# A change to a kernel

A Trainium2 kernel in raw Bass. Each change is traced through the code before it is run; then its result is given, and at the end why.

## The inputs

From the reference program:

~~~python
D_MODEL = 1024
BATCH = 1
SEQ = 256
DEPTH = 1
GRID_W = 64
CTX_LEN = 256
N_MIXERS = 4
N_MOD = 6
EPS = 1e-6
FFN_HIDDEN = -(-8 * D_MODEL // (3 * 256)) * 256
GLA_HEADS = 4
GLA_QK = D_MODEL // 2
GLA_VD = D_MODEL
GLA_DK = GLA_QK // GLA_HEADS
GLA_DV = GLA_VD // GLA_HEADS
GLA_RANK = 16
GLA_GATE_NORM = 16.0
GLA_CHUNK = 64
GLA_IN = 2 * GLA_QK + GLA_VD + D_MODEL + 2 * GLA_RANK
HY_SHORT = 3
HY_BANDS = 16
HY_EMB = 1 + 2 * HY_BANDS
HY_FILTER_DIM = 64
HY_DECAY_TARGET = 1e-2
HY_FAST_DECAY = 0.3
HY_SLOW_DECAY = 1.5
ML_HEADS = 4
ML_INNER = 2 * D_MODEL
ML_DH = ML_INNER // ML_HEADS
ML_BLOCK = 4
ML_NBLOCKS = ML_INNER // ML_BLOCK
ML_CONV = 3
ML_CHUNK = 64
S5_GROUP = 16
S5_GROUPS = D_MODEL // S5_GROUP
S5_STATE = 64
S5_DT_MIN = 1e-3
S5_DT_MAX = 1e-1
N_GLA = (DEPTH + 3) // N_MIXERS
N_HY = (DEPTH + 2) // N_MIXERS
N_ML = (DEPTH + 1) // N_MIXERS
N_S5 = DEPTH // N_MIXERS
CHUNK = 64
A_HEADS = 8
A_DK = 128
A_DV = 128
A_CONV = 4
A_W = A_HEADS * A_DV
B_HEADS = 16
def setup_inputs(seed=0):
    out = dict(first_inputs(seed))
    for name, value in second_inputs(seed + 1).items():
        if name != "x":
            out[name + "_2"] = value
    return out
def setup_inputs(seed=0):
    import zlib
    import numpy as np
    out = dict(_drawn_inputs(seed))
    spreads = {}
    factors = {'gla_norm_g': 5.529,
     'b_ada_2': 3.086,
     'b_gate_2': 8.0,
     'a_log_2': 5.908,
     'norm_a_2': 8.0,
     'rel_bias_2': 5.005,
     'ln1_b_2': 2.781,
     'b_conv_ffn_2': 7.932,
     'ln2_b_2': 2.849}
    for name, (base, spread) in spreads.items():
        noise = np.random.default_rng([zlib.crc32(name.encode()), seed]).standard_normal(out[name].shape)
        drawn = base * np.exp(spread * noise) if base else spread * noise
        out[name] = jnp.asarray(drawn.astype(out[name].dtype))
    for name, factor in factors.items():
        out[name] = (out[name] * factor).astype(out[name].dtype)
    return out
~~~

## The kernel

This version passes the check below. Parts that the changes do not touch are left out, as marked.

~~~python
from contextlib import ExitStack
import concourse.bass as bass
from concourse import mybir
import numpy as np
F32 = mybir.dt.float32
F32R = mybir.dt.float32r
I32 = mybir.dt.int32
ALU = mybir.AluOpType
ACT = mybir.ActivationFunctionType
AX_X = mybir.AxisListType.X
P = 128
D = 1024
KT = D // P
T = 256
CHUNK = 64
HALF = 1024
NCH = T // CHUNK
FFN = 2816
FT = FFN // P
GH, GDK, GDV = 4, 128, 256
DH, DDK = 8, 128
BH, BDH = 16, 64
REL = 320
EPS_RMS, EPS_LN = 1e-6, 1e-5
# ... lines 25 to 48 stand in the diff
COL, NCOL = {}, 0
# ... lines 50 to 56 stand in the diff
SOLVE_COUNTS = {"at_ready": 1, "solve_masked": 1, "solve_copied": 9, "tt_ready": 5}
SOLVE_WAITS = [
    [("at_ready", 1)],
    [("solve_masked", 1)],
# ... lines 61 to 81 left out
def tended(step):
    order = [s for s in FILL if isinstance(s, tuple) and (isinstance(s[0], int) or s[0] == "head")]
    if step == ("head", 0):
        return FILL["delta_norm"]
    if step in order[1:]:
# ... lines 87 to 93 stand in the diff
            return scope.enter_context(nc.sbuf_tensor(name, shape, dt))
        signals = {}
        def S(name):
            if name not in signals:
                signals[name] = ctx.enter_context(nc.semaphore(name))
            return signals[name]
        PB = ctx.enter_context(nc.psum_tensor("panel_banks", [P, TURNS, 512], F32))
        MB = ctx.enter_context(nc.psum_tensor("work_banks", [P, 4, 512], F32))
        raw = sb("raw", [P, RAW, HALF])
        whi = sb("w_hi", [P, PARTS, HALF], F32R)
        wlo = sb("w_lo", [P, PARTS, HALF], F32R)
        xt = sb("x_t", [P, KT, T])
        cols = sb("columns", [P, NCOL])
# ... lines 107 to 113 stand in the diff
        m16 = masks[:, 1, :]
        d32 = masks[:, 2, :]
        d64 = masks[:, 3, :]
        modc = sb("mod_cols", [P, 48, 2])
        mod2 = sb("mod2_cols", [P, 48])
        cact = sb("c_act", [P, 2, 8])
        sc_a = sb("scale_a", [P, 2, 8])
# ... lines 121 to 127 stand in the diff
        w_ba = sb("w_beta_a", [P, KT, 16])
        hrow = sb("head_rows", [DH, 2])
        def col(name, i=0, n=1):
            return cols[:, COL[name] + i:COL[name] + i + n]
        with ExitStack() as scope:
            hhi = sb("act_hi", [P, 16, T], F32R, scope)
            hlo = sb("act_lo", [P, 16, T], F32R, scope)
# ... lines 135 to 138 left out
        def arena(name, size, scope):
            tensor, at = sb(name, [P, size], F32, scope), [0]
            def take(*shape, at_=None):
                n = int(np.prod(shape))
                start = at[0] if at_ is None else at_
                if at_ is None:
                    at[0] += n
                assert start + n <= size, (name, start + n, size)
                names = "abcd"[:len(shape)]
                view = tensor[:, start:start + n]
                if len(shape) > 1:
                    view = view.rearrange(f"p ({' '.join(names)}) -> p {' '.join(names)}",
                                          **{k: v for k, v in zip(names, shape)})
                return view
# ... lines 153 to 155 left out
        with ExitStack() as scope:
            take = arena("gla_work", WORK, scope)
            g_q = take(GH, T)
            g_k = take(GH, 2 * T)
# ... lines 160 to 174 stand in the diff
            xc = take(KT, T, at_=e_at + 2048)
            sq1 = take(KT, 2 * T, at_=e_at + 4096)
            mod_rows = take(8, 256, at_=GH * T)[0:2]
            h1 = take(KT, 2 * T, at_=s_at)
            g_sq = take(GH, 2, T, at_=e_at + 2048)
            g_rs = take(GH, T, at_=e_at + 4096)
# ... lines 181 to 231 left out
        def _(sp):
            for u in range(2 * len(stream)):
                if u >= RAW:
                    kind, i = stream[(u - RAW) // 2]
                    sp.wait_ge(S(RELEASE[kind]), 2 * i + u % 2 + 1)
# ... lines 237 to 243 left out
        def _(pool):
            made = [0]
            def step(ins):
                made[0] += 1
                ins.then_inc(S("constants"), 1)
                pool.wait_ge(S("constants"), made[0])
            def keep(t, compare, base, pattern, cm, fill=0.0):
                step(pool.affine_select(out=t, in_=t, compare_op=compare, fill=fill, base=base,
                                        pattern=pattern, channel_multiplier=cm))
# ... lines 253 to 259 left out
            def make_masks(which):
                for t, base, pattern, cm, size in which:
                    step(pool.memset(t, 1.0))
                    same_block(t, size)
                    if pattern:
                        keep(t, ALU.is_ge, base, pattern, cm)
                    else:
# ... lines 267 to 273 stand in the diff
            step(pool.memset(wgp, 0.0))
            assert made[0] == CONSTANTS, made[0]
            for d in range(2):
# ... lines 277 to 284 stand in the diff
            assert made[0] == ALL_CONSTANTS, made[0]
            pool.wait_ge(S("qk_sums"), 2)
            pool.memset(sel, 1.0).then_inc(S("selectors"), 1)
            pool.wait_ge(S("selectors"), 1)
# ... lines 289 to 291 left out
        def _(pe):
            split = [0]
            turn = [0]
# ... lines 295 to 299 left out
            def take_turn():
                t = turn[0]
                turn[0] += 1
                if t >= TURNS:
                    pe.wait_ge(S("panel_evacuated"), t - TURNS + 1)
                return t % TURNS
            def three_pass(out_, weights, moving, start, stop):
                (a_hi, a_lo), (b_hi, b_lo) = weights, moving
                for p, (a, b) in enumerate(((a_hi, b_hi), (a_hi, b_lo), (a_lo, b_hi))):
                    ins = pe.matmul(out_, a, b, start=start and p == 0, stop=stop and p == 2,
                                    skip_group_check=True)
                return ins
            def quarter(j, h, m, b, x_unit, nf=1, ready=None):
# ... lines 313 to 320 left out
                if m:
                    ins.then_inc(S("multiplied"), 1)
# ... lines 323 to 336 left out
            def token_panel(j, x_unit, tiles):
                b = [take_turn() for _ in range(len(tiles) // 2)]
                for h in range(2):
                    open_half(j, h)
                    for n, tile in enumerate(tiles):
                        ins = token_quarter(j, h, n, b[n // 2], x_unit, tile)
                    ins.then_inc(S("multiplied"), 1)
            def row_product(a):
                if a >= TURNS:
                    pe.wait_ge(S("rows_read"), a - TURNS + 1)
# ... lines 347 to 364 left out
            pe.wait_ge(S("constants"), CONSTANTS)
# ... lines 366 to 380 left out
            ins.then_inc(S("glr_sum"), 1)
            pair = lambda k: 2 * k
# ... lines 383 to 387 left out
            for i in range(8):
                if i >= 3:
                    pe.wait_ge(S("gate_biased"), i - 2)
                pe.matmul(MB[:, i % 3, :], wgp[:, i * P:i * P + P], glr, start=True, stop=True)\
# ... lines 392 to 462 stand in the diff
                    ins = pe.matmul(MB[:, bank, 0:T], ones[:, 0:P], src[:, k, :], start=(k == 0),
                                    stop=(k == KT - 1))
                if r == 3:
                    ins.then_inc(S(signal), 1)
            single = lambda k: k
            turn[0] = first["gla_out"][1]
            pe.wait_ge(S("gla_read"), 4)
            for n in range(4):
# ... lines 471 to 477 stand in the diff
            for r in range(4):
                if r == 0:
                    pe.wait_ge(S("norm_factor"), 2)
# ... lines 481 to 484 left out
            def project_hidden(j, first_turn, name):
                turn[0] = first_turn
                banks = []
                for i in range(11):
                    for h in range(2):
# ... lines 490 to 499 left out
                        ins.then_inc(S("multiplied"), 1)
# ... lines 501 to 528 left out
            def fill(step):
                while filled[0] < FILL.get(step, 0):
# ... lines 531 to 537 left out
                    else:
                        ins = token_quarter(j + q // 4, q // 2 % 2, q % 2, held[0], single, (0, q % 2 * P))
                        if q % 2:
                            ins.then_inc(S("multiplied"), 1)
# ... lines 542 to 574 left out
            for t in range(2):
# ... lines 576 to 586 left out
                for p, (name, lhs, rhs) in enumerate(steps):
                    for sem, count in SOLVE_WAITS[p]:
                        pe.wait_ge(S(sem), count + t * SOLVE_COUNTS[sem])
                    bank = 2 * (p % 2)
# ... lines 591 to 611 left out
            for c in range(NCH):
                p0, t = CHUNK * (c % 2), c // 2
# ... lines 614 to 669 left out
            def band_out(h):
# ... lines 671 to 677 left out
                pe.matmul(o, bv[:, 0, vcols], bpt[:, h % 2, 0:T], start=False, stop=True,
                          skip_group_check=True).then_inc(S("band_out"), 1)
# ... lines 680 to 716 left out
        def _(act):
            def exp_table():
                act.preload_act_table_set("natural_log_exp_and_others")
# ... lines 720 to 728 left out
            def then(ins):
                steps[0] += 1
                ins.then_inc(S("act_step"), 1)
                act.wait_ge(S("act_step"), steps[0])
            def upper_half(v):
                while done[0] <= min(v, 2 * N_SPLIT - 1):
# ... lines 735 to 737 left out
                    if v_ >= PARTS:
                        act.wait_ge(S("multiplied"), v_ - PARTS + 1)
# ... lines 740 to 742 left out
            def upper_parts(j):
                upper_half(2 * j + 1)
            def product(j):
                upper_half(2 * j + 4)
                act.wait_ge(S("multiplied"), 2 * j + 2)
            def factor(out_, sums, n, which, name):
                then(act.activation(out_, sums, ACT.Ln, scale=1.0 / n, bias=eps[:, which:which + 1]))
                act.activation(out_, out_, ACT.Exp, scale=-0.5).then_inc(S(name), 1)
# ... lines 751 to 757 left out
            act.wait_ge(S("constants"), CONSTANTS)
# ... lines 759 to 761 left out
            for a in range(N_ROWS):
# ... lines 763 to 766 left out
                act.activation(mod_rows[:, a, :], PB[0:2, a % TURNS, 0:256], ACT.Copy).then_inc(S("rows_read"), 1)
# ... lines 768 to 772 left out
            for k in range(KT):
                for s in range(2):
                    act.wait_ge(S("h1_scaled"), 2 * k + s + 1)
                    o = h1[:, k, s * T:s * T + T]
                    ins = act.activation(o, o, ACT.Identity, bias=modc[:, k, s:s + 1])
                ins.then_inc(S("h1_ready"), 1)
                if k:
# ... lines 780 to 849 stand in the diff
                    if bias is None:
                        ins = act.activation(hhi[:, base + k, :], src(k), ACT.Copy)
                    else:
                        ins = act.activation(hhi[:, base + k, :], src(k), ACT.Identity, bias=bias(k))
                    ins.then_inc(S(done_name), 1)
            upper_tiles("gla_gated", lambda k: g_o[:, k // 2, k % 2, :], "gla_hi")
            def evacuate_scaled(b, r, scale):
                act.activation(sq2[:, 2 * r:2 * r + 2, :], pair(b), ACT.Square).then_inc(S("squares"), 1)
# ... lines 858 to 860 left out
                ins.then_inc(S("panel_evacuated"), 1)
            act.wait_ge(S("gains_ready"), 1)
            for i in range(4):
                if i < 2:
                    product(j)
                act.wait_ge(S("multiplied"), 2 * j + 2)
# ... lines 867 to 870 left out
            def flat(v):
                return v.rearrange("p a b -> p (a b)")
# ... lines 873 to 885 left out
            def hidden_upper(i, name):
                act.wait_ge(S(name), i + 1)
                act.activation(fhi[:, i, :], f_g[:, i % 2, :], ACT.Copy).then_inc(S("panel_evacuated"), 1)
            for i in range(22):
                product(j)
                act.activation(f_s[:, i % 2, :], bank()[:, 0:T], ACT.Silu).then_inc(S("hidden_silu"), 1)
# ... lines 892 to 900 left out
            act.wait_ge(S("multiplied"), 2 * j)
            banks = [bank() for _ in range(4)]
            for r in range(4):
                act.activation(sq2[:, 2 * r:2 * r + 2, :], pair(banks[r]), ACT.Square).then_inc(S("squares"), 1)
            act.wait_ge(S("gains_ready"), 2)
            for r in range(4):
                for m in range(2):
                    f = 2 * r + m
                    ins = act.activation(y1[:, f, :], banks[r][:, m * T:m * T + T], ACT.Identity,
                                         scale=gcol[:, f:f + 1])
                ins.then_inc(S("panel_evacuated"), 1)
# ... lines 912 to 921 left out
            act.activation(hrow[:, 0:1], hrow[:, 0:1], ACT.Exp).then_inc(S("rows_act"), 1)
            act.wait_ge(S("rows_ready"), 2)
            act.activation(hm[:, 3, :], hm[:, 5, :], ACT.Exp).then_inc(S("rows_act"), 1)
            for i in range(12):
                product(j)
                b = bank()
                for m in range(2):
                    ins = act.activation(cy[:, i % 2, m, :], b[:, m * T:m * T + T], ACT.Identity,
                                         scale=col("conv_a_2", 72 + 2 * i + m))
# ... lines 931 to 933 left out
                act.activation(qkv[:, 2 * i:2 * i + 2, :], cy[:, i % 2, :, :], ACT.Silu)\
                    .then_inc(S("panel_evacuated"), 1)
                j += 1
            for i in range(4):
                product(j)
                act.activation(zs[:, 2 * i:2 * i + 2, :], pair(bank()), ACT.Silu).then_inc(S("panel_evacuated"), 1)
                upper_parts(j + 2)
                if i < 2:
                    act.wait_ge(S("panel_evacuated"), first["z"][1])
# ... lines 943 to 946 left out
            def tend(step):
                while 2 * taken[0] + 2 <= tended(step):
                    g = taken[0]
                    upper_half(2 * j + g + PARTS)
                    if g % 2 and g < 24:
                        i = g // 2
                        act.wait_ge(S("multiplied"), 2 * j + g + 1)
# ... lines 954 to 1003 left out
            def evacuate_gates(i):
                act.wait_ge(S("multiplied"), 2 * (j + 12 + i) + 2)
                b = bank()
                for m in range(2):
                    ins = act.activation(ga[:, 2 * i + m, :], b[:, m * T:m * T + T], ACT.Identity,
                                         bias=col("b_gate_2", 2 * i + m))
# ... lines 1010 to 1059 left out
            for i in range(4):
                product(j)
                b = bank()
                for m in range(2):
                    f = 2 * i + m
                    ins = act.activation(y3[:, f, :], b[:, m * T:m * T + T], ACT.Identity,
                                         scale=mod2[:, 16 + f:17 + f])
# ... lines 1067 to 1069 left out
            def layer_norm(count, name, dst, done_name):
# ... lines 1071 to 1078 left out
                for k in range(KT):
                    act.wait_ge(S("ln_scaled"), 8 * (count - 1) + k + 1)
# ... lines 1081 to 1084 left out
            def h4_upper(k):
                act.wait_ge(S("h4_ready"), k + 1)
                act.activation(hhi[:, k, :], h2[:, k, :], ACT.Copy).then_inc(S("h4_hi"), 1)
# ... lines 1088 to 1090 left out
            for i in range(22):
                product(j)
                b = bank()
                for m in range(2):
                    ins = act.activation(f_u[:, i % 2, m, :], b[:, m * T:m * T + T], ACT.Identity,
                                         scale=col("conv_ffn_2", 88 + 22 * m + i),
                                         bias=col("b_conv_ffn_2", 22 * m + i))
# ... lines 1098 to 1109 left out
            act.wait_ge(S("multiplied"), 2 * j)
            for r in range(4):
                b = bank()
                for m in range(2):
                    f = 2 * r + m
                    ins = act.activation(y3[:, f, :], b[:, m * T:m * T + T], ACT.Identity,
                                         scale=mod2[:, 40 + f:41 + f])
                ins.then_inc(S("panel_evacuated"), 1)
            layer_norm(2, "ln2_b_2", f_out, "out_ready")
        @block.vector
        def _(dve):
            done = [0]
            steps = [0]
            def then(ins):
                steps[0] += 1
                ins.then_inc(S("dve_step"), 1)
                dve.wait_ge(S("dve_step"), steps[0])
# ... lines 1127 to 1135 left out
            def lower_parts(j):
                lower_half(2 * j + 1)
            def flat(v):
                return v.rearrange("p a b -> p (a b)")
            def lower(dst, full, upper, name):
                dve.tensor_tensor(dst, full, upper.bitcast(F32), ALU.subtract).then_inc(S(name), 1)
            def over_tokens(v, n=T):
                return v.unsqueeze(2).to_broadcast([v.shape[0], v.shape[1], n])
            def over_tiles(v, n):
                return v.unsqueeze(1).to_broadcast([v.shape[0], n, v.shape[1]])
            fed = [0]
            def accumulate(count=1):
                for _ in range(count):
                    n = fed[0]
                    fed[0] += 1
                    if n in (0, 16):
                        dve.wait_ge(S("c_wide"), 1 + n // 16)
                    for h in range(2):
                        u = 2 * place[("A", n)] + h
                        dst = modc[:, 16 + 2 * n + h, 0:1] if n < 16 else mod2[:, 2 * n - 32 + h:2 * n - 31 + h]
                        dve.wait_ge(S(f"landed{u % RAW}"), 16 * (u // RAW + 1))
                        dve.tensor_tensor_reduce(raw[:, u % RAW, :], raw[:, u % RAW, :], cwide[:], 1.0, 0.0,
                                                 ALU.mult, ALU.add, dst).then_inc(S("accumulated"), 1)
            dve.wait_ge(S("constants"), CONSTANTS)
# ... lines 1160 to 1173 left out
            for k in range(KT):
                for s in range(2):
                    dve.scalar_tensor_tensor(h1[:, k, s * T:s * T + T], (xt[:], xc)[s][:, k, :],
                                             sc_a[:, s, k:k + 1], rs[:, s * T:s * T + T], ALU.mult, ALU.mult)\
                        .then_inc(S("h1_scaled"), 1)
                if k >= 2:
                    h1_lower(k - 2)
            h1_lower(6)
# ... lines 1182 to 1259 stand in the diff
                    ins = dve.scalar_tensor_tensor(g_o[:, h, v, :], PB[:, h, v * T:v * T + T],
                                                   col("gla_norm_g", v), g_r[:, 2 * h + v, :], ALU.mult, ALU.mult)
                ins.then_inc(S("gla_read"), 1)
            dve.wait_ge(S("gla_read"), 4)
# ... lines 1264 to 1270 stand in the diff
                if bias is None:
                    ins = dve.tensor_tensor(lo, src, hi, ALU.subtract)
                else:
                    ins = dve.scalar_tensor_tensor(lo, src, bias, hi, ALU.add, ALU.subtract)
# ... lines 1275 to 1293 left out
            def add_normed(r):
                dve.wait_ge(S("dve_step"), steps[0])
                dve.tensor_tensor(group(xt, r), group(xt, r), group(y1, r), ALU.add).then_inc(S("x_new"), 1)
            def normed(count, r):
                if r == 0:
                    dve.wait_ge(S("norm_factor"), count)
# ... lines 1300 to 1304 left out
            dve.wait_ge(S("panel_evacuated"), 22)
# ... lines 1306 to 1315 left out
            def hidden_lower(i, evacuated, name):
                dve.wait_ge(S("panel_evacuated"), evacuated + i + 1)
# ... lines 1318 to 1345 left out
            dve.wait_ge(S("panel_evacuated"), first["qkv"][1])
            def make_h3(k):
# ... lines 1348 to 1351 left out
                dve.tensor_scalar(h3[:, k, :], xt[:, k, :], sc_a[:, 1, k:k + 1], mod2[:, k:k + 1],
                                  ALU.mult, ALU.add).then_inc(S("h3_ready"), 1)
# ... lines 1354 to 1369 left out
            dve.wait_ge(S("constants"), ALL_CONSTANTS)
# ... lines 1371 to 1643 left out
def kernel(**inputs):
# ... lines 1645 to 1647 left out
    laid = _lay_out(inputs)
    arrays, args = {}, []
    for name in _ARGS:
        v = laid[name]
        arrays[f"in_{name}"] = v
        args.append(nc.dram_tensor(f"in_{name}", v.shape, mybir.dt.from_np(v.dtype), kind="ExternalInput").ap())
    args.append(nc.dram_tensor("out_x", (P, KT, T), F32, kind="ExternalOutput").ap())
# ... lines 1655 to 1657 left out
~~~

## The check

Each version is built for the chip and then run in the instruction-level simulator with its race detector on. The run must end, and the outputs must be finite and agree with the reference within bounds. A version can fail by a data race, a semaphore race, a deadlock, NaN or inf, wrong values, a read of memory that it has not written, or a refusal by the build. The simulator fills memory that was never written with NaN and refuses most reads of bytes that still belong to an earlier tile.

## Change 1, to the kernel above

~~~diff
--- before.py
+++ after.py
@@ -25,24 +25,26 @@
 ALPHA = 2.0 ** 0.25
 NEG = -1e30
 RAW, PARTS, TURNS = 6, 4, 4
-LAYERS = [("mod_first", "R", 8), ("gla_k", "SAA", 2), ("gla_v", "SAA", 4), ("gla_q", "S", 2),
-          ("gla_r", "S", 4), ("gla_out", "SA", 4), ("ffn_in", "SA", 22),
+LAYERS = [("mod_first", "R", 8), ("gla_k", "S", 2), ("gla_q", "S", 2), ("gla_r", "S", 2), ("gla_r_rest", "SA", 2),
+          ("gla_v", "SAA", 4), ("mods", "A", 2), ("gla_out", "SA", 4), ("ffn_in", "SA", 22),
           ("ffn_out", "SA", 2), ("ffn_out_rest", "S", 9), ("qkv", "S", 12), ("z", "S", 4),
           ("band_q", "S", 4), ("band_k", "S", 4), ("band_v", "S", 4), ("gates", "S", 8),
           ("branch_a", "S", 4), ("branch_b", "S", 4), ("mix", "S", 4), ("up", "S", 22),
           ("down", "S", 11)]
+LAID = {"gla_k": 0, "gla_v": 2, "gla_q": 6, "gla_r": 8, "gla_r_rest": 10}
 def plan_stream():
-    stream, first, count_of = [], {}, {"S": 0, "R": 0, "A": 0}
+    laid, first, stream, count_of = [], {}, [], {"S": 0, "R": 0, "A": 0}
     turn = 0
     for layer, pattern, count in LAYERS:
         first[layer] = (count_of["S"], turn)
-        for _ in range(count):
+        for n in range(count):
             for kind in pattern:
+                laid.append((kind, LAID[layer] + n if kind == "S" and layer in LAID else count_of[kind]))
                 stream.append((kind, count_of[kind]))
                 count_of[kind] += 1
-        turn += {"gla_k": 2 * count, "gla_v": 2 * count, "mod_first": 0, "ffn_out": 4, "ffn_out_rest": 0, "band_v": 2 * count,
+        turn += {"gla_k": 2 * count, "gla_v": 2 * count, "mod_first": 0, "mods": 0, "ffn_out": 4, "ffn_out_rest": 0, "band_v": 2 * count,
                  "down": 4, "gates": count + BH // 4}.get(layer, count)
-    return stream, first
+    return laid, first, stream
 COLUMNS = [("c", 8), ("c_ctx", 8), ("mod_b", 48), ("norm_g", 32), ("gla_b_gate", 8), ("gla_norm_g", 2),
            ("b_ada_2", 48), ("b_gate_2", 16), ("conv_a_2", 96), ("norm_a_2", 1), ("ln1_g_2", 8), ("ln1_b_2", 8),
            ("ln2_g_2", 8), ("ln2_b_2", 8), ("conv_ffn_2", 132), ("b_conv_ffn_2", 44)]
@@ -50,7 +52,7 @@
 for _name, _n in COLUMNS:
     COL[_name] = NCOL
     NCOL += _n
-CONSTANTS, ALL_CONSTANTS = 15, 33
+CONSTANTS, GLA_CONSTANTS, ALL_CONSTANTS = 13, 19, 37
 N_SPLIT = sum(count * pattern.count("S") for _, pattern, count in LAYERS)
 N_ROWS = 8
 RELEASE = {"S": "parts_ready", "R": "row_product", "A": "accumulated"}
@@ -87,7 +89,7 @@
         return FILL[order[order.index(step) - 1]]
     return FILL.get(step, 0)
 def two_blocks(nc, panels, x, ctx_x, columns, c_rows, w_glr, w_gate, w_beta_a, head_rows, rel_bias, out):
-    stream, first = plan_stream()
+    _, first, stream = plan_stream()
     place = {entry: n for n, entry in enumerate(stream)}
     with ExitStack() as ctx:
         def sb(name, shape, dt=F32, scope=ctx):
@@ -107,7 +109,7 @@
         ident = sb("ident", [P, P])
         ones = sb("ones", [P, T])
         causal_t = sb("causal_t", [P, P])
-        causal_dn = sb("causal_dn", [P, P])
+        twice_diag = sb("twice_diag", [P, P])
         cwide = sb("c_wide", [P, D])
         masks = cwide[:].rearrange("p (a b) -> p a b", a=8)
         m16t = masks[:, 0, :]
@@ -121,7 +123,10 @@
         gcol = sb("gate_cols", [P, 8])
         rs = sb("rs", [P, 512])
         eps = sb("eps", [P, 4])
-        dec = sb("g_decay", [P, 8, NCH])
+        dec = sb("g_decay", [P, 8, 4])
+        ends = sb("g_ends", [P, 8])
+        above = rs[:, T:T + P]
+        below = rs[:, T + P:T + 2 * P]
         mod_flat = modc[:].rearrange("p a b -> p (a b)")
         gl_tok = mod_flat[:, 0:48].rearrange("p (a b c) -> p a b c", a=3, b=2)
         gl_end = mod_flat[:, 48:80].rearrange("p (a b) -> p a b", a=DH)
@@ -160,15 +165,18 @@
             g_v = take(4, D)
             g_r = take(KT, T)
             g_x = take(8, 2 * T)
-            g_kt = take(4, 8, P, at_=take.at[0] - 4096)
+            g_a = take(GH, 4, T, at_=take.at[0] - 4096)
             e_at = take.at[0]
-            g_e1 = take(8, T)
-            g_e2 = take(8, T)
-            g_e3 = take(8, 2 * T)
+            g_q1 = take(8, T)
+            g_k1 = take(8, T)
+            resets = take(8 * T, at_=e_at + 2048)
+            g_soft = take(8, 2 * T)
+            g_k3 = take(8, T, at_=e_at + 4096)
+            g_q3 = take(8, T, at_=e_at + 6144)
             s_at = take.at[0]
-            g_s = take(8, GDV)
-            g_sc = take(16, P)
-            g_o = take(GH, 2, T, at_=s_at)
+            g_q2 = take(2, GH, P)
+            g_k2 = take(2, GH, P)
+            g_o = take(GH, 2, T)
             wgp = take(8 * P, at_=e_at)[0:32, :]
             glr = take(2 * T, at_=e_at + 1024)[0:32, :]
             wgl = take(KT, 32, at_=e_at + 1536)
@@ -267,7 +275,9 @@
                         v = t.rearrange("p (b c) -> p b c", c=size)
                         keep(v, ALU.is_ge, -(size // 2), [[-size, P // size], [0, size]], 1)
                         keep(v, ALU.is_ge, size // 2 - 1, [[0, P // size], [-1, size]], 0)
-            make_masks([(causal_t[:], 0, [[1, P]], -1, 64), (causal_dn[:], 0, [[-1, P]], 1, 64)])
+            step(pool.memset(twice_diag[:], 1.0))
+            keep(twice_diag[:], ALU.not_equal, 0, [[-1, P]], 1, 2.0)
+            make_masks([(causal_t[:], 0, [[1, P]], -1, 64)])
             step(pool.memset(eps[:, 0:1], EPS_RMS))
             step(pool.memset(eps[:, 1:2], EPS_LN))
             step(pool.memset(eps[:, 2:3], 1.0))
@@ -277,8 +287,13 @@
                 pool.dma_start(wgp[16 * d:16 * d + 16, 512 * d:512 * d + 512], w_gate[d])\
                     .then_inc(S("gate_w_landed"), 16)
             pool.wait_ge(S("h1_lo"), KT)
-            pool.wait_ge(S("glr_sum"), 1)
-            pool.memset(g_sc, 0.0).then_inc(S("scores_zeroed"), 1)
+            step(pool.memset(resets, 1.0))
+            step(pool.memset(resets.rearrange("p (a b) -> p a b", b=T)[:, :, 0], 0.0))
+            step(pool.memset(above, 1.0))
+            keep(above, ALU.is_ge, -1, [[-1, P]], 1)
+            step(pool.memset(below, 1.0))
+            keep(below, ALU.is_ge, -1, [[1, P]], -1)
+            assert made[0] == GLA_CONSTANTS, made[0]
             pool.wait_ge(S("accumulated"), 80)
             make_masks([(m16t, -1, [[1, P]], -1, 16), (m16, -1, [[-1, P]], 1, 16),
                         (d32, 0, None, 0, 32), (d64, 0, None, 0, 64)])
@@ -392,71 +407,59 @@
                     .then_inc(S("gate_sum"), 1)
             panel(j, pair, 2)
             j += 1
-            for _ in range(4):
-                token_panel(j, pair, [(0, 0), (0, P), (1, 0), (1, P)])
-                j += 1
             for _ in range(6):
                 panel(j, pair)
                 j += 1
-            pe.wait_ge(S("gate_biased"), 8)
-            pe.wait_ge(S("keys_decayed"), 1)
-            for d in range(2):
-                for t in range(2):
+            for i in range(4):
+                if i == 3:
+                    pe.wait_ge(S("gate_biased"), 8)
+                    pe.wait_ge(S("ctx_keys"), 1)
                     for h in range(GH):
-                        ins = pe.matmul(MB[:, d * 2 + t, h * P:h * P + P], g_e2[:, d * 4 + h, t * P:t * P + P],
-                                        g_e1[:, d * 4 + h, t * P:t * P + P], start=True, stop=True)
-                    ins.then_inc(S("scores"), 1)
-            pe.wait_ge(S("end_keys"), 1)
-            for n in range(8):
-                t, half = (2, 3, 0, 1)[n // 2], n % 2
-                if n < 4:
-                    pe.wait_ge(S("scores_masked"), n + 1)
-                else:
-                    pe.wait_ge(S("keys_turned"), n - 3)
-                for i in range(4):
-                    ins = pe.transpose(MB[:, n % 4, i * P:i * P + P],
-                                       g_e3[:, half * 4 + i, t * P:t * P + P], ident[:])
-                ins.then_inc(S("keys_transposed"), 1)
+                        for t in range(2):
+                            for d in range(2):
+                                ins = pe.matmul(MB[:, h, t * T:t * T + T], g_k3[:, 4 * d + h, t * P:t * P + P],
+                                                g_q3[:, 4 * d + h, :], start=(d == 0), stop=(d == 1))
+                        ins.then_inc(S("ctx_scores"), 1)
+                token_panel(j, pair, [(0, 0), (0, P), (1, 0), (1, P)])
+                j += 1
+            pe.wait_ge(S("lat_keys"), 1)
+            for h in range(GH):
+                pe.wait_ge(S("ctx_weights"), h + 1)
+                for n, (key, query) in enumerate(((g_k1[:, h, 0:P], g_q1[:, h, 0:P]), (g_k2[:, 0, h, :], g_q2[:, 0, h, :]),
+                                                  (g_k2[:, 1, h, :], g_q2[:, 1, h, :]),
+                                                  (g_k1[:, 4 + h, P:T], g_q1[:, 4 + h, P:T]))):
+                    ins = pe.matmul(MB[:, h, n * P:n * P + P], key, query, start=True, stop=True)
+                ins.then_inc(S("lat_scores"), 1)
+            def values(h, tiles, last):
+                for v in range(2):
+                    for n in tiles:
+                        ins = pe.matmul(PB[:, h, v * T:v * T + T], g_v[:, n, h * GDV + v * P:h * GDV + v * P + P],
+                                        g_a[:, h, n, :], start=(n == 2 and v == 0), stop=(n == 1),
+                                        skip_group_check=True)
+                if last:
+                    ins.then_inc(S("gla_done"), 1)
             pe.wait_ge(S("panel_evacuated"), 18)
+            for h in (0, 1):
+                values(h, (2, 3), False)
+            for b, i0, t in ((0, 4, 0), (1, 0, 1)):
+                pe.wait_ge(S("lat_weights"), b + 1)
+                for h in range(GH):
+                    ins = pe.matmul(MB[:, b, h * P:h * P + P], g_k1[:, i0 + h, t * P:t * P + P],
+                                    g_q1[:, i0 + h, t * P:t * P + P], start=True, stop=True)
+                ins.then_inc(S("other_scores"), 1)
+            for h in (2, 3):
+                values(h, (2, 3), False)
+            pe.wait_ge(S("lat_weights"), GH)
+            pe.wait_ge(S("weights_ready"), 2)
             for h in range(GH):
-                begun = False
-                for t in range(2):
-                    for v in range(2):
-                        for d in range(2):
-                            pe.matmul(PB[:, h, v * T + t * P:v * T + t * P + P],
-                                      g_v[:, t, h * GDV + v * P:h * GDV + v * P + P],
-                                      g_sc[:, (d * 2 + t) * 4 + h, :], start=not begun, stop=False,
-                                      skip_group_check=True)
-                            begun = True
-            pe.wait_ge(S("keys_turned"), 8)
-            for i in range(8):
-                for t in (2, 3):
-                    ins = pe.matmul(MB[:, i // 2, (i % 2) * 256:(i % 2) * 256 + 256], g_kt[:, t, i, :],
-                                    g_v[:, t, (i % 4) * GDV:(i % 4) * GDV + GDV], start=(t == 2), stop=(t == 3))
-                ins.then_inc(S("state_sum"), 1)
-            for s in range(NCH):
-                for i in range(8):
-                    d, h = i // 4, i % 4
-                    c = s if d == 0 else NCH - 1 - s
-                    pe.wait_ge(S("state_new"), 8 * s + i // 2 * 2 + 2)
-                    for v in range(2):
-                        ins = pe.matmul(PB[:, h, v * T + c * CHUNK:v * T + c * CHUNK + CHUNK],
-                                        g_s[:, i, v * P:v * P + P], g_e1[:, i, c * CHUNK:c * CHUNK + CHUNK],
-                                        start=False, stop=(s == NCH - 1 and d == 1), skip_group_check=True)
-                    if s < NCH - 1:
-                        p0 = CHUNK * (c % 2)
-                        ins = pe.matmul(MB[:, i // 2, (i % 2) * 256:(i % 2) * 256 + 256],
-                                        g_kt[p0:p0 + CHUNK, c // 2, i, :],
-                                        g_v[p0:p0 + CHUNK, c // 2, h * GDV:h * GDV + GDV], start=True, stop=True)
-                        ins.then_inc(S("state_sum"), 1)
-                    else:
-                        ins.then_inc(S("gla_done"), 1)
+                values(h, (0, 1), True)
             for h in range(GH):
                 pe.wait_ge(S("gla_squares"), h + 1)
                 for v in range(2):
-                    ins = pe.matmul(MB[:, h // 2, (h % 2) * T:(h % 2) * T + T], ones[:, 0:P], g_sq[:, h, v, :],
+                    ins = pe.matmul(MB[:, 2 + h // 2, (h % 2) * T:(h % 2) * T + T], ones[:, 0:P], g_sq[:, h, v, :],
                                     start=(v == 0), stop=(v == 1))
-            ins.then_inc(S("gla_norm_sum"), 1)
+                if h % 2:
+                    ins.then_inc(S("gla_norm_sum"), 1)
             def norm_part(name, count, r, src, bank=0, signal="norm_sum"):
                 pe.wait_ge(S(name), count + r + 1)
                 for k in (2 * r, 2 * r + 1):
@@ -471,7 +474,7 @@
                 panel(j, single, ready=None if n else "gla_lo")
                 j += 1
                 if n == 0:
-                    pe.wait_ge(S("gla_factor"), 1)
+                    pe.wait_ge(S("gla_factor"), 2)
                 else:
                     norm_part("squares", 0, n - 1, sq2)
             norm_part("squares", 0, 3, sq2)
@@ -780,70 +783,72 @@
                     h1_upper(k - 1)
             h1_upper(KT - 1)
             widen_c(1)
+            exp_table()
             upper_parts(1)
-            j = 0
-            for i in range(2):
-                product(j)
-                for m in range(2):
-                    act.activation(g_k[:, 2 * i + m, :], PB[:, (2 * j + m) % TURNS, :], ACT.Copy)\
-                        .then_inc(S("panel_evacuated"), 1)
-                upper_parts(j + 2)
-                j += 1
-            for i in range(4):
-                product(j)
-                for m in range(2):
-                    act.activation(g_v[:, 2 * m:2 * m + 2, i * GDV:i * GDV + GDV],
-                                   PB[:, (2 * j + m) % TURNS, :].rearrange("p (a b) -> p a b", a=2), ACT.Copy)\
-                        .then_inc(S("panel_evacuated"), 1)
-                upper_parts(j + 2)
-                j += 1
-                x4, e4 = (v[:, i // 2 * 4:i // 2 * 4 + 4, :] for v in (g_x, g_e3))
-                if i == 0:
-                    act.wait_ge(S("gate_biased"), 8)
-                    exp_table()
-                if i % 2 == 0:
-                    then(act.activation(e4, x4, ACT.Abs))
-                if i in (1, 2):
-                    then(act.activation(e4, e4, ACT.Exp, scale=-1.0))
-                if i % 2:
-                    act.activation(e4, e4, ACT.Ln, bias=eps[:, 2:3]).then_inc(S("gate_soft"), 1)
-            turn = first["gla_q"][1]
+            turn = 0
             def bank():
                 nonlocal turn
                 turn += 1
                 return PB[:, (turn - 1) % TURNS, :]
             def pair(b):
                 return b.rearrange("p (a b) -> p a b", a=2)
+            j = 0
+            for i in range(2):
+                product(j)
+                for m in range(2):
+                    act.activation(g_k[:, 2 * i + m, :], bank(), ACT.Copy).then_inc(S("panel_evacuated"), 1)
+                upper_parts(j + 2)
+                j += 1
+                x4, e4 = (v[:, 4 * i:4 * i + 4, :] for v in (g_x, g_soft))
+                act.wait_ge(S("gate_biased"), 4 * i + 4)
+                then(act.activation(e4, x4, ACT.Abs))
+                then(act.activation(e4, e4, ACT.Exp, scale=-1.0))
+                act.activation(e4, e4, ACT.Ln, bias=eps[:, 2:3]).then_inc(S("gate_soft"), 1)
             for i in range(2):
                 product(j)
                 act.activation(g_q[:, 2 * i:2 * i + 2, :], pair(bank()), ACT.Copy).then_inc(S("panel_evacuated"), 1)
                 upper_parts(j + 2)
                 j += 1
             act.wait_ge(S("cumulated"), 1)
-            act.activation(g_e1, g_x[:, :, 0:T], ACT.Exp, scale=1 / 16).then_inc(S("gate_exp"), 1)
-            act.activation(g_e2, g_x[:, :, 0:T], ACT.Exp, scale=-1 / 16).then_inc(S("gate_exp"), 1)
-            upper_parts(j + 2)
-            act.wait_ge(S("end_diff"), 1)
-            act.activation(g_e3, g_e3, ACT.Exp, scale=1 / 16).then_inc(S("gate_exp"), 1)
+            act.activation(g_k1, g_q1, ACT.Exp, scale=-1 / 16).then_inc(S("gate_exp"), 1)
+            act.activation(dec[:], dec[:], ACT.Exp, scale=1 / 16)
+            act.activation(g_q1, g_q1, ACT.Exp, scale=1 / 16).then_inc(S("gate_exp"), 1)
+            for i in range(8):
+                ins = act.activation(g_k3[:, i, :], g_x[:, i, T:2 * T], ACT.Exp, scale=-1 / 16, bias=ends[:, i:i + 1])
+            ins.then_inc(S("gate_exp"), 1)
             for i in range(4):
                 product(j)
                 act.activation(g_r[:, 2 * i:2 * i + 2, :], pair(bank()), ACT.Silu).then_inc(S("panel_evacuated"), 1)
                 upper_parts(j + 2)
                 j += 1
+            for i in range(4):
+                if i < 3:
+                    product(j)
+                act.wait_ge(S("multiplied"), 2 * j + 2)
+                for m in range(2):
+                    act.activation(g_v[:, 2 * m:2 * m + 2, i * GDV:i * GDV + GDV], pair(bank()), ACT.Copy)\
+                        .then_inc(S("panel_evacuated"), 1)
+                if i == 3:
+                    continue
+                upper_parts(j + 2)
+                j += 1
+                if i == 2:
+                    for h in range(GH):
+                        act.wait_ge(S("ctx_scores"), h + 1)
+                        act.activation(g_a[:, h, 2:4, :], pair(MB[:, h, :]), ACT.Copy).then_inc(S("ctx_weights"), 1)
+            j += 1
             exp_table()
-            for n in range(8):
-                t, half = (2, 3, 0, 1)[n // 2], n % 2
-                act.wait_ge(S("keys_transposed"), n + 1)
-                act.activation(g_kt[:, t, half * 4:half * 4 + 4, :].rearrange("p a b -> p (a b)"),
-                               MB[:, n % 4, :], ACT.Copy).then_inc(S("keys_turned"), 1)
-            act.wait_ge(S("gla_done"), 8)
             for h in range(GH):
+                act.wait_ge(S("lat_scores"), h + 1)
+                act.activation(g_a[:, h, 0:2, :], pair(MB[:, h, :]), ACT.Copy).then_inc(S("lat_weights"), 1)
+            for h in range(GH):
+                act.wait_ge(S("gla_done"), h + 1)
                 act.activation(g_sq[:, h].rearrange("p a b -> p (a b)"), PB[:, h, :], ACT.Square)\
                     .then_inc(S("gla_squares"), 1)
             upper_parts(13)
-            act.wait_ge(S("gla_norm_sum"), 1)
-            factor(g_rs.rearrange("p a b -> p (a b)"), MB[:, 0:2, :].rearrange("p a b -> p (a b)"), GDV, 0,
-                   "gla_factor")
+            for n in range(2):
+                act.wait_ge(S("gla_norm_sum"), n + 1)
+                factor(g_rs[:, 2 * n:2 * n + 2, :].rearrange("p a b -> p (a b)"), MB[:, 2 + n, :], GDV, 0, "gla_factor")
             def upper_tiles(name, src, done_name, base=0, ready=0, bias=None):
                 for k in range(KT):
                     act.wait_ge(S(name), ready + k + 1)
@@ -1182,78 +1187,79 @@
             h1_lower(7)
             dve.wait_ge(S("glr_sum"), 1)
             dve.tensor_copy(glr, MB[0:32, 0, :]).then_inc(S("glr_ready"), 1)
-            accumulate(2)
             lower_parts(1)
             for i in range(8):
                 dve.wait_ge(S("gate_sum"), i + 1)
                 dve.tensor_scalar(g_x[:, i, :], MB[:, i % 3, :], col("gla_b_gate", i), None, ALU.add)\
                     .then_inc(S("gate_biased"), 1)
-            for j in range(2, 7):
-                accumulate(2)
-                lower_parts(j)
-            for i in range(8):
-                if i % 4 == 0:
-                    dve.wait_ge(S("gate_soft"), i // 4 + 1)
-                    x4, e4 = g_x[:, i:i + 4, :], g_e3[:, i:i + 4, :]
-                    then(dve.scalar_tensor_tensor(flat(x4), flat(x4), 0.0, flat(e4), ALU.min, ALU.subtract))
-                for a, n in [(c * CHUNK, CHUNK) for c in range(NCH)] + [(T, T)]:
-                    v = g_x[:, i, a:a + n]
-                    if i >= 4:
-                        v = v[:, ::-1]
-                    ins = dve.tensor_tensor_scan(v, ones[:, 0:n], v, 0.0, ALU.mult, ALU.add)
-                if i % 3 == 2:
-                    lower_parts(7 + i // 3)
+            lower_parts(2)
+            dve.wait_ge(S("constants"), GLA_CONSTANTS)
+            for d in range(2):
+                dve.wait_ge(S("gate_soft"), d + 1)
+                x4, e4 = flat(g_x[:, 4 * d:4 * d + 4, :]), flat(g_soft[:, 4 * d:4 * d + 4, :])
+                then(dve.scalar_tensor_tensor(x4, x4, 0.0, e4, ALU.min, ALU.subtract))
+                x4 = x4 if d == 0 else x4[:, ::-1]
+                then(dve.tensor_tensor_scan(x4, resets, x4, 0.0, ALU.mult, ALU.add))
+                lower_parts(3 + d)
+            for d in range(2):
+                lat = g_x[:, 4 * d:4 * d + 4, 0:T].rearrange("p h (t c) -> p h t c", c=P)
+                mid, tile, end = (63, 0, T - 1) if d == 0 else (64, 1, 0)
+                edge = lat[:, :, tile, P - 1 if d == 0 else 0]
+                dve.tensor_tensor(g_q1[:, 4 * d:4 * d + 4, :].rearrange("p h (t c) -> p h t c", c=P), lat,
+                                  lat[:, :, :, mid:mid + 1].to_broadcast([P, GH, 2, P]), ALU.subtract)
+                of = dec[:, 4 * d:4 * d + 4, :]
+                dve.tensor_copy(of[:, :, 0:2], lat[:, :, :, mid])
+                dve.tensor_tensor(of[:, :, 2], lat[:, :, 1 - tile, mid], edge, ALU.subtract)
+                dve.tensor_tensor(of[:, :, 3], edge, lat[:, :, tile, mid], ALU.subtract)
+                ins = dve.tensor_scalar(ends[:, 4 * d:4 * d + 4], g_x[:, 4 * d:4 * d + 4, T + end], 1 / 16, None, ALU.mult)
             ins.then_inc(S("cumulated"), 1)
-            dve.wait_ge(S("cumulated"), 1)
-            for d in range(2):
-                b = g_x[:, 4 * d:4 * d + 4, 0:T].rearrange("p h (c t) -> p h c t", t=CHUNK)
-                e = CHUNK - 1 if d == 0 else 0
-                dve.tensor_tensor(g_e3[:, 4 * d:4 * d + 4, 0:T].rearrange("p h (c t) -> p h c t", t=CHUNK),
-                                  b[:, :, :, e:e + 1].to_broadcast([P, GH, NCH, CHUNK]), b, ALU.subtract)
-                b = g_x[:, 4 * d:4 * d + 4, T:2 * T]
-                e = T - 1 if d == 0 else 0
-                ins = dve.tensor_tensor(g_e3[:, 4 * d:4 * d + 4, T:2 * T],
-                                        b[:, :, e:e + 1].to_broadcast([P, GH, T]), b, ALU.subtract)
-            ins.then_inc(S("end_diff"), 1)
+            lower_parts(5)
             dve.wait_ge(S("panel_evacuated"), first["gla_r"][1])
             dve.wait_ge(S("gate_exp"), 2)
             for d in range(2):
-                e = g_e1[:, 4 * d:4 * d + 4, :].rearrange("p h (c t) -> p h c t", t=CHUNK)
-                end = CHUNK - 1 if d == 0 else 0
-                ins = dve.tensor_copy(dec[:, 4 * d:4 * d + 4, :], e[:, :, :, end])
+                q4 = g_q1[:, 4 * d:4 * d + 4, :]
+                ins = dve.scalar_tensor_tensor(flat(q4), flat(q4), GDK ** -0.5, flat(g_q), ALU.mult, ALU.mult)
             then(ins)
+            lower_parts(6)
             for d in range(2):
-                q4 = g_e1[:, 4 * d:4 * d + 4, :]
-                dve.scalar_tensor_tensor(flat(q4), flat(q4), GDK ** -0.5, flat(g_q), ALU.mult, ALU.mult)
-                k4 = g_e2[:, 4 * d:4 * d + 4, :]
-                ins = dve.tensor_tensor(k4, k4, g_k[:, :, 0:T], ALU.mult)
-            ins.then_inc(S("keys_decayed"), 1)
-            lower_parts(10)
+                q4, q3 = (v[:, 4 * d:4 * d + 4, :].rearrange("p h (t c) -> p h t c", c=P) for v in (g_q1, g_q3))
+                dve.tensor_tensor(q3, q4, dec[:, 4 * d:4 * d + 4, 0:2].unsqueeze(3).to_broadcast([P, GH, 2, P]), ALU.mult)
             dve.wait_ge(S("gate_exp"), 3)
             for d in range(2):
-                k4 = g_e3[:, 4 * d:4 * d + 4, :]
-                ins = dve.tensor_tensor(k4, k4, g_k, ALU.mult)
-            ins.then_inc(S("end_keys"), 1)
-            lower_parts(11)
+                k3 = g_k3[:, 4 * d:4 * d + 4, :]
+                ins = dve.tensor_tensor(k3, k3, g_k[:, :, T:2 * T], ALU.mult)
+            ins.then_inc(S("ctx_keys"), 1)
+            lower_parts(7)
+            for d in range(2):
+                k1 = g_k1[:, 4 * d:4 * d + 4, :]
+                ins = dve.tensor_tensor(k1, k1, g_k[:, :, 0:T], ALU.mult)
+            then(ins)
+            accumulate()
+            lower_parts(8)
+            for d in range(2):
+                qt, kt = (T - P, 0) if d == 0 else (0, T - P)
+                of = dec[:, 4 * d:4 * d + 4, :]
+                dve.tensor_tensor(g_q2[:, d], g_q1[:, 4 * d:4 * d + 4, qt:qt + P],
+                                  of[:, :, 2:3].to_broadcast([P, GH, P]), ALU.mult)
+                ins = dve.tensor_tensor(g_k2[:, d], g_k1[:, 4 * d:4 * d + 4, kt:kt + P],
+                                        of[:, :, 3:4].to_broadcast([P, GH, P]), ALU.mult)
+            ins.then_inc(S("lat_keys"), 1)
+            accumulate()
+            lower_parts(9)
+            for i in range(4):
+                accumulate(2)
+                if i < 2:
+                    lower_parts(10 + i)
+            dve.wait_ge(S("lat_weights"), GH)
+            for b, mask in ((0, above), (1, below)):
+                dve.wait_ge(S("other_scores"), b + 1)
+                diag = g_a[:, :, b, b * P:b * P + P]
+                then(dve.copy_predicated(diag, over_tiles(mask.bitcast(I32), GH),
+                                         MB[:, b, :].rearrange("p (a b) -> p a b", a=GH)))
+                dve.tensor_tensor(diag, diag, over_tiles(twice_diag[:], GH), ALU.mult).then_inc(S("weights_ready"), 1)
+            accumulate(2)
             dve.wait_ge(S("accumulated"), 24)
             then(dve.tensor_tensor(modc[:, 16:40, 0], modc[:, 16:40, 0], col("mod_b", 16, 24), ALU.add))
-            dve.wait_ge(S("scores_zeroed"), 1)
-            for g in range(4):
-                dve.wait_ge(S("scores"), g + 1)
-                mask = (causal_t, causal_dn)[g // 2]
-                dve.copy_predicated(g_sc[:, 4 * g:4 * g + 4, :], over_tiles(mask[:].bitcast(I32), 4),
-                                    MB[:, g, :].rearrange("p (a b) -> p a b", a=4)).then_inc(S("scores_masked"), 1)
-            for i in range(8):
-                dve.wait_ge(S("state_sum"), i // 2 * 2 + 2)
-                dve.tensor_copy(g_s[:, i, :], MB[:, i // 2, (i % 2) * 256:(i % 2) * 256 + 256])\
-                    .then_inc(S("state_new"), 1)
-            for s in range(NCH - 1):
-                for i in range(8):
-                    c = s if i < 4 else NCH - 1 - s
-                    dve.wait_ge(S("state_sum"), 8 * (s + 1) + i // 2 * 2 + 2)
-                    dve.scalar_tensor_tensor(g_s[:, i, :], g_s[:, i, :], dec[:, i, c:c + 1],
-                                             MB[:, i // 2, (i % 2) * 256:(i % 2) * 256 + 256], ALU.mult, ALU.add)\
-                        .then_inc(S("state_new"), 1)
             for h in range(GH):
                 dve.wait_ge(S("gla_squares"), h + 1)
                 for v in range(2):
@@ -1264,7 +1270,7 @@
             dve.tensor_tensor(gcol[:], modc[:, 16:24, 0], col("norm_g", 8, 8), ALU.mult)\
                 .then_inc(S("gains_ready"), 1)
             lower_parts(13)
-            dve.wait_ge(S("gla_factor"), 1)
+            dve.wait_ge(S("gla_factor"), 2)
             def lower_tile(k, src, name, base=0, bias=None):
                 dve.wait_ge(S(name + "_hi"), k + 1)
                 hi, lo = hhi[:, base + k, :].bitcast(F32), hlo[:, base + k, :]
~~~

### Trace

1. The hunks in order.
- `LAYERS`, `plan_stream`: panels run as k, q, r, v; A entries move; a third value `laid` is returned.
- Constants: 13, 19, 37.
- Buffers: `twice_diag` replaces `causal_dn`; `dec` has 4 columns by literal; `ends` is new; `above` and `below` are views of `rs[:, T:2T]`.
- Arena: `g_a`, `g_q1`, `g_k1`, `resets`, `g_soft`, `g_k3`, `g_q3`, `g_q2`, `g_k2`, `g_o`.
- Pool: new masks and resets; the `glr_sum` wait and `g_sc` are dropped.
- PE: state recurrence replaced by `ctx_scores`, `lat_scores`, `other_scores`, `values`. Norm sums move to MB banks 2 and 3.
- ACT: new order; `gate_soft`, `gate_exp`, `ctx_weights`, `lat_weights`, two `gla_factor`.
- DVE: one scan per direction, midpoint differences, masks, `weights_ready`, accumulates moved.

2. Counts. Each size-64 triangular mask takes one memset, two block keeps and one keep, so 4 steps. Before: 8 + 7 = 15. Now: 2 for `twice_diag` + 4 + 7 = 13. The Pool block adds memset, memset, memset, keep, memset, keep = 6, giving 19. The remaining 18 give 37. All three asserts hold.

3. Stream. A entries ahead of gla_out: 2 + 8 + 2 = 12, as the old 4 + 8. S panels: 2+2+2+2+4 = 12. Turns: k 0, q 4, r 6, r_rest 8, v 10, gla_out 18. ACT calls `bank()` 4+2+4+8 = 18 times, so `panel_evacuated` 18 matches. `laid` sends S2 to source 6, S4 to 8, S6 to 10 and S8 to 2, the former file order. The layout code that consumes it is left out; `laid` sits in the first place, where `stream` was.

4. Can the raw ring (3 entries) deadlock? Positions: S6=0, A0=1, S7=2, A1=3, S8=4, A2=5, A3=6, S9=7, A4=8, A5=9, S10=10, A6=11, A7=12, S11=13, A8=14, A9=15, A10=16, A11=17, S12=18, A12=19, S13=20. DVE runs S7, A0, S8, A1, S9, A2, A3, S10, A4, A5, S11, A6..A9. S9 needs position 4 released, and A3 before it needs A1: both done. S10 needs S9, with A4 and A5 needing A2 and A3: done. S11 needs S10. ACT at j=10 runs `upper_half(24)`, S12, which needs A9; DVE reaches A9 in `for i in range(4): accumulate(2)`, before `dve.wait_ge(S("lat_weights"), GH)`. S13 would need A11, issued only after that wait; the i == 3 trip skips `product` and `upper_parts`, and `upper_parts(13)` stands after `gla_done`. No cycle there.

5. Early ACT/DVE handshakes. ACT i=0 waits `gate_biased` 4, i=1 waits 8; both come before DVE's `lower_parts(2)`. But does product(1) need S2? `upper_half(6)` asks S3's first half, needing multiplied 3, panel 1 half 0, whose parts DVE readied in `lower_parts(1)`. DVE's `lower_parts(3)` needs ACT's `upper_parts(3)`, which precedes the second gate chain. `lower_parts(4)` needs ACT at j=2, which waits only for panels. `cumulated` follows, and ACT waits for it after j=3. PE waits for `ctx_keys` at panel 11; DVE gives it after `lower_parts(6)` and `gate_exp` 3. It closes.

6. Arena offsets from e_at: `g_q1` 0..2048, `g_k1` and `resets` 2048..4096, `g_soft` 4096..8192 over `g_k3` and `g_q3`, `g_q2` 8192..9216, `g_k2` 9216..10240, `g_o` 10240..12288. The old total was also 12288. `wgp`, `glr` and `wgl` end at 1792, inside `g_q1`, which DVE writes after all eight `gate_sum`. `resets` lies over `xc`; Pool waits `h1_lo` 8, after every h1 scaling read. That same wait protects `rs`. Dropping `glr_sum` is harmless on Pool, because h1 starts at 8192; DVE, which writes `g_q2` there, waits `glr_sum` itself.

7. `g_a` has 4096 elements and covers all of `g_x`. ACT's first write follows `ctx_scores`, after its own last `g_x` read and after `cumulated` for DVE's. ACT writes `g_k1` over `resets` only after `cumulated`, so both scans are finished. `g_sq` over `g_k1` comes after `gla_done`, behind PE's `other_scores` matmuls in program order. `g_rs` over `g_k3` is after `ctx_scores`.

8. Scan. x4 flattens to 4·512 = 2048; `resets` is zero at each multiple of 256. Reversed, the zeros still meet segment starts. Each chained pair sits in `then`; the Vector page of the Trainium skill says that the DRAIN after each op does not make a same-engine read after a write safe, and that a semaphore removes the stale read. The q1 product, k1 product and copy_predicated also use `then`; q3, q2 and k2 read only settled data.

9. Decay algebra. Forward q1 = exp((x−mid)/16), k1 its inverse. `dec` 0:2 gives exp(mid/16), so q3 = exp(x/16). k3 = exp((end−x)/16) with end at 2T−1 forward and T backward, matching the removed `end_diff`. Cross tile: q2 carries exp(x−edge), k2 exp(edge−x); d=0 pairs query tile 1 with key tile 0, d=1 the reverse. Columns n·128 with `pair` land as (key 0, query 1) and (key 1, query 0). Exponents span at most 64 positions from the midpoint, as the old chunk did.

10. Masks. `above` is p−f−1 ≥ 0, key after query, and takes backward scores for tile 0, whose base is forward. `below` takes forward scores for tile 1, whose base is backward. The diagonal counts in both directions with decay 1, hence 2.0. Selection replaces the unwanted side, so no large value is multiplied by zero.

11. PSUM. `ctx_scores` writes MB 0..3 after `gate_biased` 8. `lat_scores` h waits for `ctx_weights` h+1. `other_scores` on banks 0 and 1 wait for `lat_weights` 1 and 2. Norm sums in banks 2 and 3 follow `lat_weights` 4, and ACT reads bank 2 while PE is on bank 3. In `values`, only n=2, v=0 starts; the v=1 half finds its bits clear and overwrites, as the PSUM page of the Trainium skill gives. Tiles 0 and 1 then add. `gla_done` counts 4, and each reader waits h+1. DVE reads PB h after ACT's square of that bank.

12. Tail. `gla_factor` reaches 2 and both waits ask for 2. `accumulated` 24 equals twelve entries, after the last `accumulate(2)`. ACT's j ends at 12. The left-out lines might still name `causal_dn`; nothing printed does.

13. Weighing: no fault was followed to a failure. The riskiest new access is `g_a` over `g_x`, closed by `act.wait_ge(S("ctx_scores"), h + 1)` together with `cumulated`; the riskiest wait is S12's landing, closed by A8 and A9 preceding `lat_weights`. The forecast is a pass, with residual doubt over unseen uses of renamed values.

Verdict before the run: it passes the check (chance of passing: 84 in 100).

### Result

The version passed the check. It also gave the right result on a Trainium2 chip.

## Why change 1 passed

A near version deadlocked:

~~~text
DeadlockException: Deadlock detected!
simulate(): machine quiescent with 52 timeline(s) still parked — deadlock:
  core 0 I-10765: parked on SemWait { wait: SyncWait { sync_type: semaphore, id: 135, ant_name: Some("lat_weights"), wait_mode: sem_ge_imm, wait_value: Some(4), wait_reg: None }, receive_overhead_ns: 11 }
  core 0 I-179: parked on SemWait { wait: SyncWait { sync_type: semaphore, id: 108, ant_name: Some("accumulated"), wait_mode: sem_ge_imm, wait_value: Some(21), wait_reg: None }, receive_overhead_ns: 0 }
[cut]
~~~

From that version to this one:

~~~diff
--- before.py
+++ after.py
@@ -32,16 +32,18 @@
           ("branch_a", "S", 4), ("branch_b", "S", 4), ("mix", "S", 4), ("up", "S", 22),
           ("down", "S", 11)]
+LAID = {"gla_k": 0, "gla_v": 2, "gla_q": 6, "gla_r": 8, "gla_r_rest": 10}
 def plan_stream():
-    stream, first, count_of = [], {}, {"S": 0, "R": 0, "A": 0}
+    laid, first, stream, count_of = [], {}, [], {"S": 0, "R": 0, "A": 0}
     turn = 0
     for layer, pattern, count in LAYERS:
         first[layer] = (count_of["S"], turn)
-        for _ in range(count):
+        for n in range(count):
             for kind in pattern:
+                laid.append((kind, LAID[layer] + n if kind == "S" and layer in LAID else count_of[kind]))
                 stream.append((kind, count_of[kind]))
                 count_of[kind] += 1
         turn += {"gla_k": 2 * count, "gla_v": 2 * count, "mod_first": 0, "mods": 0, "ffn_out": 4, "ffn_out_rest": 0, "band_v": 2 * count,
                  "down": 4, "gates": count + BH // 4}.get(layer, count)
-    return stream, first
+    return laid, first, stream
 COLUMNS = [("c", 8), ("c_ctx", 8), ("mod_b", 48), ("norm_g", 32), ("gla_b_gate", 8), ("gla_norm_g", 2),
            ("b_ada_2", 48), ("b_gate_2", 16), ("conv_a_2", 96), ("norm_a_2", 1), ("ln1_g_2", 8), ("ln1_b_2", 8),
@@ -88,5 +90,5 @@
     return FILL.get(step, 0)
 def two_blocks(nc, panels, x, ctx_x, columns, c_rows, w_glr, w_gate, w_beta_a, head_rows, rel_bias, out):
-    stream, first = plan_stream()
+    _, first, stream = plan_stream()
     place = {entry: n for n, entry in enumerate(stream)}
     with ExitStack() as ctx:
@@ -821,5 +823,7 @@
                 j += 1
             for i in range(4):
-                product(j)
+                if i < 3:
+                    product(j)
+                act.wait_ge(S("multiplied"), 2 * j + 2)
                 for m in range(2):
                     act.activation(g_v[:, 2 * m:2 * m + 2, i * GDV:i * GDV + GDV], pair(bank()), ACT.Copy)\
~~~

The place most easily broken is ACT's last value-panel trip, `i == 3`, `j` = 11. The near version ran `product(j)` there, which calls `upper_half(26)`: the first half of S13. Counted from S6 as 0, S13 is entry 20, behind A12 (19). With `RAW` = 6 halves, three entries, A12's first load must wait for A10's first half, so `accumulated` must reach 2·10 + 1 = 21. DVE has consumed only A0 to A9 by then, leaving it at 20, and stands at `dve.wait_ge(S("lat_weights"), GH)`. ACT gives `lat_weights` only after the loop. The message prints two of these waits, `lat_weights` 4 at I-10765 and `accumulated` 21 at I-179. ACT's own wait, likely on S13's landing, is cut.

`if i < 3:` ends the cycle, and `act.wait_ge(S("multiplied"), 2 * j + 2)` still waits for panel 11. At `i` = 2, `product(j)` asks only for S12, entry 18, which needs A9, released before DVE's wait. S13 is split at `upper_parts(13)`, after `gla_done`, when DVE can run A10 and A11. The rule comes from the code, with the message confirming it. The `LAID` hunks concern which data each panel loads and play no part in the parked waits; their lack in the near version is a separate matter, not run to a result.

The trace in hindsight. Step 4 decided it: it placed S12 at 18 and S13 at 20, found A9 consumed before `lat_weights`, and noted that "the i == 3 trip skips `product` and `upper_parts`". The skip of `product` is what the near version lacked. The recount gives the same 13, 19 and 37 constants, 18 turns, arena end 12288, and `accumulated` 24. The trace named A11 for S13; the parked load is the one before it, A12 on A10, a consistent earlier link.

Step 2 rested on the unseen `same_block`, step 3 on the unseen layout code for `laid`, step 12 on unseen uses of `causal_dn`. The pass settles these doubts for the build and the simulated values; the stated chip result supports the values there too.

To carry over. When a kernel reorders a shared in-order load ring, check each prefetch hidden in a helper such as `product(j)`: find the entry it asks for, the release that its load and the loads before it need, and whether the releasing engine waits for something the prefetching engine signals later.
